# A change to a kernel

A Trainium2 kernel in raw Bass. Each change is traced through the code before it is run; then its result is given, and at the end why.

## The inputs

From the reference program:

~~~python
D_MODEL = 1024
BATCH = 1
SEQ = 1024
DEPTH = 1
CHUNK = 64
CONV_WIDTH = 3
CONV_DIM = D_MODEL // 2
CONV_GROUPS = 8
RET_HEADS = 4
RET_DIM = D_MODEL - CONV_DIM
RET_HEAD_DIM = RET_DIM // RET_HEADS
MIX_DIM = CONV_DIM + RET_DIM
IN_DIM = 3 * CONV_DIM + 4 * RET_DIM
D_FF = 4 * D_MODEL
ROPE_BASE = 10000.0
DECAY_OFFSET = 5.0
EPS = 1e-6
N_MOD = 6
A_HEADS = 8
A_HEAD_DIM = 64
A_WIDTH = A_HEADS * A_HEAD_DIM
IDX_HEADS = 4
IDX_DIM = 64
TOPK_MAX = 256
B_HEADS = 8
B_NOPE_DIM = 64
B_ROPE_DIM = 32
B_QK_DIM = B_NOPE_DIM + B_ROPE_DIM
B_V_DIM = 64
B_WIDTH = B_HEADS * B_V_DIM
Q_LORA = 256
KV_LORA = 128
ROPE_THETA = 10000.0
REL_BUCKETS = 32
REL_MAX_DIST = 128
N_BRANCHES = 2
D_FF_2 = 4 * D_MODEL
Q_BLOCK = 128
NEG_INF = -1e30
IN_SIZES = (A_WIDTH, A_HEAD_DIM, A_HEAD_DIM, IDX_HEADS * IDX_DIM, IDX_DIM, IDX_HEADS,
            Q_LORA, KV_LORA, B_ROPE_DIM, N_BRANCHES * D_MODEL)
D_IN = sum(IN_SIZES)
_drawn_inputs = setup_inputs
def setup_inputs(seed=0):
    out = dict(first_inputs(seed))
    for name, value in second_inputs(seed + 1).items():
        if name != "x":
            out[name + "_2"] = value
    return out
def setup_inputs(seed=0):
    import zlib
    import numpy as np
    out = dict(_drawn_inputs(seed))
    spreads = {}
    factors = {'b_ada': 2.948,
     'g_post_mix': 2.99,
     'g_pre_mlp': 3.041,
     'g_post_mlp': 3.231,
     'attn_norm_g_2': 6.442,
     'b_gate_2': 8.0,
     'q_latent_norm_g_2': 8.0,
     'kv_latent_norm_g_2': 8.0,
     'mlp_norm_g_2': 9.009,
     'final_norm_g_2': 7.423}
    for name, (base, spread) in spreads.items():
        noise = np.random.default_rng([zlib.crc32(name.encode()), seed]).standard_normal(out[name].shape)
        drawn = base * np.exp(spread * noise) if base else spread * noise
        out[name] = __import__('jax').numpy.asarray(drawn.astype(out[name].dtype))
    for name, factor in factors.items():
        out[name] = (out[name] * factor).astype(out[name].dtype)
    return out
~~~

## The kernel

This version passes the check below. Parts that the changes do not touch are left out, as marked.

~~~python
from contextlib import ExitStack
import numpy as np
import concourse.bass as bass
from concourse import mybir
F32 = mybir.dt.float32
F32R = mybir.dt.float32r
BF16 = mybir.dt.bfloat16
I32 = mybir.dt.int32
ALU = mybir.AluOpType
ACT = mybir.ActivationFunctionType
AX = mybir.AxisListType.X
P = 128
S = 1024
D = 1024
KC = D // P
NB = S // P
HALF = 512
# ... lines 18 to 20 left out
CONV = 4
A_HEADS, A_DIM = 8, 64
IDX_HEADS, TOPK = 4, 256
B_HEADS, B_NOPE, B_ROPE, B_QK, B_V = 8, 64, 32, 96, 64
BUCKETS = 32
# ... lines 26 to 31 stand in the diff
VEC_A = [("c", 8), ("b_ada", 48), ("g_pre_mix", 8), ("g_post_mix", 8), ("g_pre_mlp", 8), ("g_post_mlp", 8),
         ("conv_w", 12)]
VEC_B = [("attn_norm_g_2", 8), ("b_gate_2", 16), ("q_latent_norm_g_2", 2), ("kv_latent_norm_g_2", 1),
         ("mlp_norm_g_2", 8), ("final_norm_g_2", 8)]
def vec_columns():
    at, n = {}, 0
    for name, k in VEC_A + VEC_B:
        at[name] = n
        n += k
    return at
# ... lines 42 to 44 left out
def bucket_steps():
    n = np.arange(1, 4096)
    f = np.float32
    log_b = 16 + (np.log(n.astype(f) / f(16)) / f(np.log(8.0)) * f(16)).astype(np.int32)
    b = np.where(n < 16, n, np.minimum(log_b, BUCKETS - 1))
    return [-1e9] + [float(n[np.argmax(b >= k)]) for k in range(1, BUCKETS)]
def constants():
    parts = {}
    i = np.arange(P)
    parts["ident"] = np.eye(P)
    parts["ones"] = np.ones((P, 1))
    parts["eps"] = np.full((P, 1), EPS)
    half = RET_DIM // 2
    inv = np.float32(10000.0) ** (-(np.arange(half, dtype=np.float32)) / np.float32(half))
    parts["inv1"] = np.tile(inv, 2)[:, None]
    inv2 = np.float32(10000.0) ** (-np.arange(0, B_ROPE, 2, dtype=np.float32) / np.float32(B_ROPE))
    parts["inv2"] = np.tile(inv2, 8)[:, None]
    parts["sgn1"] = np.where(i < half, 1.0, -1.0)[:, None]
    parts["sgn2"] = np.where(i % B_ROPE < 16, -1.0, 1.0)[:, None]
    parts["steps"] = np.tile(np.array(bucket_steps()), STEPQ)[:, None]
    gam = 1.0 - 2.0 ** (-5.0 - np.arange(RET_HEADS))
    j = i[:, None]
    q = i[None, :]
    allowed = (j // CHUNK) <= (q // CHUNK)
# ... lines 69 to 78 stand in the diff
        for b in range(BUCKETS):
            rep[b, t * BUCKETS + b] = 1.0
# ... lines 81 to 91 stand in the diff
        at[name] = (n, a.shape[1])
        n += a.shape[1]
    return at, np.concatenate([np.asarray(a, np.float32) for a in parts.values()], axis=1).astype(np.float32)
CONST_AT, CONST = constants()
MAGIC = 1.5 * 2.0 ** 23
PI = float(np.nextafter(np.float32(np.pi), np.float32(0)))
TWO_PI = [6.28125, float(np.float32(0.0019350051879882812)), 2 * np.pi - 6.28125 - float(np.float32(0.0019350051879882812))]
GAMMA_BLOCK = [float((1.0 - 2.0 ** (-5.0 - h)) ** P) for h in range(RET_HEADS)]
def build(nc, x, positions, w_ada, w_in, w_out, w_fc1, w_fc2, positions_2, w_in_2, w_uq_2, w_ukv_2,
          w_branch_a_2, w_branch_b_2, w_out_2, w_ff1_2, w_ff2_2, rel_bias_2, vec, const, out):
    ctx = ExitStack()
    with ctx:
        def sem(name):
            return ctx.enter_context(nc.semaphore(name))
# ... lines 106 to 109 left out
        def place(name, words, dt=F32, at=None):
            n = words * 2 if dt == BF16 else words
            start = taken[0] if at is None else at
            t = nc.alloc_sbuf_tensor_at(name, [P, n], dt, offset=base + 4 * start)
            if at is None:
                taken[0] += words
            return t
        X0 = taken[0]
# ... lines 118 to 120 left out
        L0 = taken[0]
        L = place("L", KC * S, F32R)
        Y0 = taken[0]
        Y = place("Y", KC * S)
        RAW = [place(f"RAW{j}", 1024) for j in range(2)]
# ... lines 126 to 128 left out
        SC = place("SC", 16)
# ... lines 130 to 138 left out
        K0 = taken[0]
        WKW = arena_words - K0 - 16
        WK = place("WK", WKW)
        assert WKW >= 13312, WKW
        def region(name, start, words, dt=F32):
            return place(name, words, dt, at=start)
# ... lines 145 to 147 left out
        ADA = [region(f"ADA{j}", K0 + 1024 * j, S) for j in range(4)]
        ADA_H = region("ADA_H", H0, KC * S)
        ADA_L = region("ADA_L", L0, 4 * S)
        MSUM = [region(f"MSUM{j}", a, S) for j, a in enumerate([L0 + 4096, L0 + 5120, Y0 + 4096, Y0 + 5120])]
# ... lines 152 to 160 left out
        R_QR, R_KR, R_VT, R_VTOK, R_G, R_KTOK, R_QD, R_SD = [region(n, X0 + 1024 * i, S) for i, n in enumerate(
# ... lines 162 to 168 left out
        AQP = region("AQP", X0, 4 * S)
        CQB = region("CQB", X0 + 4096, 2 * S)
        CKVB = region("CKVB", X0 + 6144, S)
        AVKR = region("AVKR", X0 + 7168, S)
# ... lines 173 to 176 left out
        SCO = region("SCO", Y0, n)
        MASK_AT = {b: P * b * (b + 1) // 2 for b in range(NB)}
        MB = region("MB", Y0 + n, P * 36 // 2, BF16)
        AKB = region("AKB", Y0 + 6528, S)
        KEY, FLIP, CAND, NEXT = [region(n, Y0 + 7632 + 8 * i, 8, I32) for i, n in enumerate(["KEY", "FLIP", "CAND", "NEXT"])]
        REACH = region("REACH", Y0 + 7664, 8)
        ROOM = region("ROOM", Y0 + 7672, 8)
        IWTOK = region("IWTOK", Y0 + 7560, 32)
        NMX = region("NMX", Y0 + 7600, 8)
        RSUM = region("RSUM", Y0 + 7608, 8)
        RINV = region("RINV", Y0 + 7616, 8)
# ... lines 188 to 197 left out
        KM = region("KM", L0, 8 * S)
        VM = region("VM", K0, 4 * S)
        PB = [region(f"PB{j}", K0 + 4096 + 1024 * j, S) for j in range(2)]
        PTS = [region(f"PTS{j}", K0 + 6144 + 1024 * j, S) for j in range(2)]
        OB = region("OB", K0 + 12288, S)
        YB = region("YB", X0 + 4096, 4 * S)
        VA = region("VA", Y0, NB * A_DIM)
        AQH = region("AQH", K0 + 8192, 4 * S, F32R)
        QS = region("QS", H0, 8 * S, F32R)
# ... lines 207 to 221 stand in the diff
        GB = [region(f"GB{j}", K0 + 2048 * j, 2 * S) for j in range(4)]
        MT = region("MT", K0 + 8192, 2 * S)
        A2H = region("A2H", Y0, 8 * S, F32R)
        A2L = region("A2L", K0, 8 * S, F32R)
        F2H = region("F2H", L0, 4 * S, F32R)
        F2L = region("F2L", L0 + 4096, 4 * S, F32R)
        F2SUM = region("F2SUM", H0, 8 * S)
        RS2 = region("RS2", K0 + 12304, S)
        XG = region("XG", Y0, 8 * S)
        OT = [region(f"OT{j}", K0 + 1024 * j, S) for j in range(4)]
        PS = ctx.enter_context(nc.psum_tensor("PS", [P, 8 * HALF], F32))
        def bank(b, n=1, rows=slice(0, P)):
            return PS[rows, b * HALF:(b + n) * HALF]
# ... lines 235 to 294 left out
        s_lg, s_nm, s_exp, s_ri = sem("logits"), sem("row_max"), sem("probabilities"), sem("probability_sum_inverse")
        s_pt, s_pte, s_pv, s_oe = sem("probs_transposed"), sem("probs_t_copied"), sem("attended"), sem("attended_scaled")
        s_bt, s_bte = sem("attended_transposed"), sem("attended_t_copied")
        s_aqh, s_kparts = sem("query_high_parts"), sem("shared_keys_split")
# ... lines 299 to 305 stand in the diff
        s_fo = [sem("final_copied_by_act"), sem("final_copied_by_dve")]
        s_out = [sem(f"out_stored{j}") for j in range(4)]
        block = ctx.enter_context(nc.Block())
        ident = IDN[:, :]
# ... lines 310 to 313 left out
        steps = SC[:, 6:7]
# ... lines 315 to 379 left out
        assert M2.w % 2 == 0
        def half(t, k, e):
            return t[:, k * S + e * HALF:k * S + (e + 1) * HALF]
        Z_LO = M1.lo + 4 * GROUPS
# ... lines 384 to 389 stand in the diff
        @block.sync
        def _(sp):
            sp.dma_start(IDN[:, :], const[:, 0:P]).then_inc(s_const, 16)
            sp.dma_start(SC[:, 0:7], const[:, P:P + 7]).then_inc(s_const, 16)
# ... lines 394 to 398 left out
            sp.dma_start(TAB[0:BUCKETS, :], rel_bias_2).then_inc(s_tab, 16)
            c = CONST_AT["rep"][0]
            sp.dma_start(REP[:, :], const[:, c:c + P]).then_inc(s_tab, 16)
            for j in range(2):
                sp.dma_start(XT[:, :].rearrange("p (b d) -> p b d", b=NB)[:, :, j * HALF:(j + 1) * HALF],
                             x.rearrange("(b p) d -> p b d", p=P)[:, :, j * HALF:(j + 1) * HALF]).then_inc(s_x[j], 16)
# ... lines 405 to 408 left out
            def load_w(w, src, kc, n):
                if w >= 2:
                    sp.wait_ge(s_w, w - 1)
                sp.dma_start(k_n(RAW[w % 2], kc, n), src).then_inc(s_raw[w % 2], 16)
            for j in range(4):
                to = [ADA_H[:, 0:4 * S], ADA_H[:, 4 * S:8 * S], ADA_L[:, :], WK[:, 0:4 * S]][j]
                sp.dma_start(to.rearrange("p (k n) -> p k n", k=4),
                             w_tile(w_ada, HALF * (j % 2), 4, D * ADA_GROUPS[j // 2], D)).then_inc(s_ada_first[j], 16)
# ... lines 417 to 437 left out
            def mlp_loads(m, up, down):
                down_v = down.rearrange("(g k p) n -> g p k n", k=4, p=P)
                def group(g):
                    for i in range(8):
                        w = 8 * g + (m.w + i)
                        sp.wait_ge(s_w, w - 1)
                        if i < 4:
                            src = up.rearrange("(k p) n -> p k n", p=P)[:, :, bass.ds(512 * g + i * P, P)]
                            dst = k_n(RAW[i % 2], KC, P)
                        else:
                            src = down_v[bass.ds(g, 1), :, :, 256 * (i - 4):256 * (i - 3)].rearrange("o p k n -> (o p) k n")
                            dst = k_n(RAW[i % 2], 4, 256)
                        sp.dma_start(dst, src).then_inc(s_raw[i % 2], 16)
# ... lines 451 to 453 left out
            for i, (kind, c0) in enumerate(Z_TILES):
                w = Z0 + i
                sp.wait_ge(s_w, w - 1)
                dst = k_n(RAW[w % 2], KC, P)
# ... lines 458 to 463 left out
                for to, c, n in pieces:
                    sp.dma_start(dst[:, :, to:to + n], w_tile(w_in_2, 0, KC, c, n)).then_inc(s_raw[w % 2], 16)
# ... lines 466 to 481 left out
            def load_branch(m):
                w = BR0 + m
                sp.wait_ge(s_w, w - 1)
                src = w_branch_b_2 if m % 2 else w_branch_a_2
                sp.dma_start(k_n(RAW[w % 2], 4, 256), w_tile(src, 0, 4, 256 * (m // 2), 256)).then_inc(s_raw[w % 2], 16)
# ... lines 487 to 494 left out
            for dst, name in ((SEL, "sel"), (REACHED, "reach")):
                c, n = CONST_AT[name]
                sp.dma_start(dst[:, :], const[:, c:c + n]).then_inc(s_c4, 16)
# ... lines 498 to 525 left out
        def _(pool):
            def split(j, w, loads, n=1024, free=True):
# ... lines 528 to 544 left out
            def halves_added(u, first):
                for e in range(2):
                    for k in range(KC):
# ... lines 548 to 553 left out
                        other = ZERO[:, 0:1].to_broadcast([P, HALF]) if k == 0 else half(ACC, 0, e)
# ... lines 555 to 562 left out
            for w in range(W_OUT0 + 8):
                if w == 0:
                    add_squares(0)
                split(w % 2, w, w // 2 + 1, free=w >= 2)
                if w == 1:
                    halves_low(0, 0)
            def mlp_splits(m, before):
                def group(g, first):
                    for i in range(8):
                        split(i % 2, 8 * g + (m.w + i), 4 * g + loads(m.w + i))
                        if first and i == 1 and before is not None:
# ... lines 574 to 581 left out
            for i in range(len(Z_TILES)):
                w = Z0 + i
                split(w % 2, w, loads(w))
# ... lines 585 to 594 left out
            for w in range(BR0, MLP2):
                split(w % 2, w, loads(w))
                if w == BR0 + 1:
                    pool.wait_ge(s_tpd, 1)
                    for c in range(4):
                        hi = chunk(AQH, c)
# ... lines 601 to 614 stand in the diff
        def _(pe):
            mm = nc.tensor.matmul
            def transpose(dst, src, n=P):
                return nc.tensor.transpose(dst, src, ident[0:n, 0:n])
            def product(w, first_of=None):
# ... lines 620 to 624 left out
                for k in range(KC):
                    if first_of is not None:
                        pe.wait_ge(first_of[0], first_of[1] + k + 1)
                    for n, (wt, a) in enumerate(((hi, H), (hi, L), (lo, H))):
                        for t in range(2):
                            last = mm(bank(b + t), wt[:, k, :], a[:, k * S + t * HALF:k * S + (t + 1) * HALF],
                                      start=(k == 0 and n == 0), stop=(k == KC - 1 and n == 2))
                last.then_inc(s_mm, 1)
            def sums(r, acc, b):
                for t in range(NB):
                    last = mm(bank(b)[:, t:t + 1], acc[:, t * P:(t + 1) * P], ones, start=True, stop=True)
                last.then_inc(s_ss, 1)
            def spread(r, b):
                pe.wait_ge(s_rs, r + 1)
                for t in range(NB):
                    last = mm(bank(b, 2)[:, t * P:(t + 1) * P], RS[:, t:t + 1].to_broadcast([P, P]), ident,
# ... lines 641 to 646 left out
            mm(bank(6)[:, 0:8], REP[0:BUCKETS, :], TAB[0:BUCKETS, :], start=True, stop=True).then_inc(s_tp, 1)
# ... lines 648 to 658 left out
            def ada(g):
                pe.wait_ge(s_msum, KC * (g + 1))
                for i in range(8):
                    last = mm(bank(6)[:, 8 * g + i:8 * g + i + 1], MSUM[g if g < 2 else 2 + g % 2][:, i * P:(i + 1) * P],
# ... lines 663 to 828 left out
            for i in range(len(Z_TILES)):
# ... lines 830 to 835 left out
                if i == LATENT_SUMS:
                    for n in range(2):
                        pe.wait_ge(s_lacc, n + 1)
                        for t in range(NB):
                            last = mm(bank(6 + n)[:, t:t + 1], (RT[0] if n == 0 else IWT)[:, t * P:(t + 1) * P], ones,
# ... lines 841 to 848 left out
            for u in range(UPS):
# ... lines 850 to 855 left out
                if u < 8:
                    for k in range(2):
                        wt = WUQ[:, k * S + u * P:k * S + (u + 1) * P]
                        for t in range(2):
                            last = mm(b[:, t * HALF:(t + 1) * HALF], wt, CQB[:, k * S + t * HALF:k * S + (t + 1) * HALF],
                                      start=(k == 0), stop=(k == 1))
                elif u < 12:
                    wt = WUKV[:, P * (u - 8):P * (u - 7)]
                    for t in range(2):
                        last = mm(b[:, t * HALF:(t + 1) * HALF], wt, CKVB[:, t * HALF:(t + 1) * HALF], start=True, stop=True)
                elif u < 16:
                    wt = WUKV[:, HALF:]
                    for t in range(2):
                        tok = (2 * (u - 12) + t) * P
                        last = mm(b[:, t * HALF:(t + 1) * HALF], CKVB[:, tok:tok + P], wt, start=True, stop=True)
                else:
                    for t in range(NB):
                        last = transpose(b[:, t * A_DIM:(t + 1) * A_DIM], AVKR[0:64, t * P:(t + 1) * P], 64)
# ... lines 874 to 880 stand in the diff
                if n < 64:
                    h = ATT[n][1]
                    for c in range(0, w, HALF):
                        cw = min(HALF, w - c)
                        end = c + cw == w
                        last = mm(dst[:, c:c + cw], QM[0:B_QK, h * S + b * P:h * S + (b + 1) * P],
                                  KM[0:B_QK, h * S + c:h * S + c + cw], start=True, stop=not end)
                        if end:
                            last = mm(dst[:, w - P:w], IDB[:, :], TRB[:, :], start=False, stop=True)
                else:
                    i = n - 64
# ... lines 892 to 898 stand in the diff
                    at = slice(i * P, (i + 1) * P)
# ... lines 900 to 913 stand in the diff
                if n:
                    pe.wait_ge(s_pte, n)
                backs = sum(m <= n - 3 for m in BACK)
                if backs:
                    pe.wait_ge(s_bte, backs)
                for t in range(ATT[n][0] + 1):
                    last = transpose(bank(4, 2)[:, t * P:(t + 1) * P], PB[n % 2][:, t * P:(t + 1) * P])
                last.then_inc(s_pt, 1)
            def attend(n):
                b = ATT[n][0]
# ... lines 924 to 926 left out
                for t in range(b + 1):
                    if n < 64:
                        v = VM[:, t * HALF + ATT[n][1] * B_V:t * HALF + (ATT[n][1] + 1) * B_V]
                    else:
                        v = VA[:, t * A_DIM:(t + 1) * A_DIM]
                    last = mm(bank(6 + n % 2)[:, 0:64], PTS[n % 2][:, t * P:(t + 1) * P], v,
# ... lines 933 to 1000 left out
        def _(act):
            A = nc.scalar.activation
            def copy_out(w, dst, fn=ACT.Copy, **kw):
                act.wait_ge(s_mm, w + 1)
                return A(dst, bank(w_bank(w), 2), fn, **kw).then_inc(s_eva, 1)
            def root(r, b, n=D):
# ... lines 1007 to 1009 left out
                A(SS[:, :], bank(b)[:, 0:NB], ACT.Sqrt, bias=eps, scale=1.0 / n).then_inc(s_std, 1)
# ... lines 1011 to 1021 left out
            A(ROT_S[:, :], CT[:, :], ACT.Sin, scale=sgn1).then_inc(s_sin, 1)
            A(ROT_C[:, :], CT[:, :], ACT.Sin, scale=0.5).then_inc(s_sin, 1)
# ... lines 1024 to 1032 left out
            for w, (kind, h, _) in enumerate(W_IN):
# ... lines 1034 to 1039 left out
                elif kind == "g":
# ... lines 1041 to 1047 left out
                    A(R_KTOK[:, :], bank(6, 2), ACT.Copy, scale=DEC[:, 1024 + h:1025 + h]).then_inc(s_r_ktok, 1)
# ... lines 1049 to 1055 left out
                    A(SS[:, :], bank(6)[:, 0:NB], ACT.Sqrt, bias=eps, scale=1.0 / RET_DIM).then_inc(s_std, 1)
# ... lines 1057 to 1060 left out
            def square(n, src):
                act.wait_ge(*added(n - 2))
                A(sq_buffer(n)[:, :], src, ACT.Square).then_inc(s_sq, 1)
# ... lines 1064 to 1070 left out
            def halves(u, r, n, first_x, first):
# ... lines 1072 to 1076 left out
                def half_root(e):
                    act.wait_ge(*((a_ss, u + 1) if e == 0 else (s_ss, r + 1)))
                    act.wait_ge(*((s_rs, r) if e == 0 else (a_rs, u + 1)))
                    at = slice(4 * e, 4 * e + 4)
                    A(SS[:, at], bank(e)[:, at], ACT.Sqrt, bias=eps, scale=1.0 / D).then_inc(a_std if e == 0 else s_std, 1)
# ... lines 1082 to 1090 left out
            def mlp_act(m, hid_hi, between=None):
                def group(g, first):
                    for i in range(4):
# ... lines 1094 to 1099 left out
                        if first and between is not None and i in between:
# ... lines 1101 to 1110 left out
            def read_tile(w, pieces):
                act.wait_ge(s_mm, w + 1)
                for n, (dst, rows, kw) in enumerate(pieces):
                    src = bank(w_bank(w), 2, rows)
                    if "split" in kw:
                        src = src.rearrange("p (i q) -> p i q", q=kw.pop("split"))
                    ins = A(dst, src, kw.pop("fn", ACT.Copy), **kw)
                    ins.then_inc(s_eva if n == len(pieces) - 1 else s_act, 1)
            every = slice(0, P)
            top, low_rows = slice(0, 64), slice(64, P)
            act.wait_ge(s_xs, 32)
            for i, (kind, c0) in enumerate(Z_TILES):
                w = Z0 + i
                if kind == "iw":
                    read_tile(w, [(IWT[0:4, :], slice(0, 4), {})])
                elif kind == "iq":
                    read_tile(w, [(chunk(IQB, (c0 - IQ) // P), every, {})])
                elif kind == "akik":
                    read_tile(w, [(AKB[0:64, :], top, {}), (IKB[64:P, :], low_rows, {}), (IKB[0:64, :], low_rows, {})])
                    m = 0
                    for b in range(2, NB):
                        n = P * (b + 1)
                        for h in range(IDX_HEADS):
# ... lines 1134 to 1136 left out
                            A(RT[m % 2][:, 0:n], bank(2 + 4 * (m % 2), 2)[:, 0:n], ACT.Relu,
                              scale=float(A_DIM) ** -0.5).then_inc(s_rel, 1)
                            m += 1
                elif kind == "avkr":
                    read_tile(w, [(AVKR[:, :], every, {})])
                    act.wait_ge(s_red2, 1)
                    A(T2S[:, :], GST[0][:, :], ACT.Sin, scale=sgn2).then_inc(s_sin2, 1)
# ... lines 1144 to 1151 stand in the diff
                    read_tile(w, [(CKVB[:, :], every, {})])
                else:
                    g = i - Z_GATE
                    if g >= 2:
                        act.wait_ge(s_gs[g % 2], 16 * (g // 2))
                    else:
                        act.wait_ge(s_sin2, 3)
                    read_tile(w, [(GST[g % 2][:, :], every, {"fn": ACT.Sigmoid, "bias": vcol("b_gate_2", g)})])
# ... lines 1160 to 1164 left out
            for u in range(UPS):
                act.wait_ge(s_up, u + 1)
                b = bank(2 * (u % 4), 2)
                if u < 8:
                    A(chunk(QM, u, rows=top), b[0:64, :], ACT.Copy, scale=float(B_QK) ** -0.5).then_inc(s_upa, 1)
# ... lines 1170 to 1177 left out
                else:
                    A(VA[:, :], b[:, 0:HALF], ACT.Copy).then_inc(s_upa, 1)
            def probs_copied(n):
                act.wait_ge(s_pt, n + 1)
# ... lines 1182 to 1186 left out
                w = P * (ATT[n][0] + 1)
                A(PTS[n % 2][:, 0:w], bank(4, 2)[:, 0:w], ACT.Copy).then_inc(s_pte, 1)
            def back_copied(j):
                act.wait_ge(s_bt, j + 1)
                if j < 4:
                    A(chunk(YB, j), bank(4, 2), ACT.Copy).then_inc(s_bte, 1)
                else:
# ... lines 1194 to 1202 stand in the diff
                act.wait_ge(s_ri, n + 1)
                at = ATT[n][0] * P + (n % 2) * 64 if n < 64 else (n % 8) * 64
                A(OB[:, at:at + 64], bank(6 + n % 2)[:, 0:64], ACT.Copy, scale=RINV[:, n % 4:n % 4 + 1]).then_inc(s_oe, 1)
            for n in range(128 + 4):
                if n < 128:
                    act.wait_ge(s_nm, n + 1)
                    if n >= 2:
# ... lines 1210 to 1216 stand in the diff
                    back_copied(BACK[n - 4])
                if 0 <= n - 1 < 128:
                    probs_copied(n - 1)
                if 0 <= n - 3 < 128:
                    scaled(n - 3)
            act.wait_ge(s_bte, 12)
            for k in range(KC):
                A(chunk(H, k), chunk(YA, k) if k < 4 else chunk(YB, k - 4), ACT.Copy).then_inc(s_hi, 1)
# ... lines 1225 to 1228 left out
            for i in range(8):
                act.wait_ge(*reads(OUT0 + i))
                square(5 * KC + i, chunk(X, i))
                A(chunk(A2H, i), chunk(X, i), ACT.Copy, scale=vcol("mlp_norm_g_2", i)).then_inc(s_hi, 1)
# ... lines 1233 to 1241 left out
            for t in range(0, NB, 2):
# ... lines 1243 to 1246 left out
                A(OT[t % 4][:, :], bank(2 * ((t + 3) % 4), 2), ACT.Copy, scale=RS[:, t:t + 1]).then_inc(s_fo[0], 1)
        @block.vector
        def _(dve):
            V = nc.vector
            own = [0]
            def link(ins):
                own[0] += 1
                ins.then_inc(s_dve, 1)
                dve.wait_ge(s_dve, own[0])
# ... lines 1256 to 1258 left out
            def low(src, k, first):
                dve.wait_ge(s_hi, first + k + 1)
                V.tensor_sub(chunk(L, k), src, chunk(H, k).bitcast(F32)).then_inc(s_lo, 1)
            def reduce_angle(t, tmp, inv):
                link(V.tensor_scalar(t, t, inv, None, ALU.mult))
                link(V.tensor_scalar(tmp, t, 1.0 / (2 * np.pi), MAGIC, ALU.mult, ALU.add))
# ... lines 1265 to 1283 left out
            def weigh(n):
                g, k = n // KC, n % KC
                if n < ADA_EARLY:
                    dve.wait_ge(s_ada_first[n // 4], 16)
                    src = [ADA_H, ADA_H, ADA_L, WK][n // 4][:, (n % 8 if g == 0 else n % 4) * S:][:, 0:S]
                else:
                    dve.wait_ge(s_ada_in[n % 4], 16 * ((n - ADA_EARLY) // 4 + 1))
                    src = ADA[n % 4][:, :]
                if n:
                    dve.wait_ge(s_msum, n)
                to = MSUM[g if g < 2 else 2 + g % 2][:, :]
                if k == 0:
                    if g >= 4:
                        dve.wait_ge(s_ada, g - 1)
                    V.tensor_scalar(to, src, SILC[:, k:k + 1], None, ALU.mult).then_inc(s_msum, 1)
                else:
                    V.scalar_tensor_tensor(to, src, SILC[:, k:k + 1], to, ALU.mult, ALU.add).then_inc(s_msum, 1)
# ... lines 1301 to 1345 left out
            def rotate(w, dst, scale, done):
                src = bank(w_bank(w), 2)
                dve.wait_ge(s_mm, w + 1)
                V.scalar_tensor_tensor(R_T[:, :], src, scale, ROT_C[:, :], ALU.mult, ALU.mult).then_inc(s_rt, 1)
# ... lines 1350 to 1357 left out
                V.tensor_add(dst[:, :], R_T[:, :], R_T2[:, :]).then_inc(done, 1)
# ... lines 1359 to 1433 left out
            def residual_and_norm(u, r, gain, first_x, scale, shift, n32, first, i):
                def half_recip(e):
                    dve.wait_ge(*((a_std, u + 1) if e == 0 else (s_std, r + 2)))
                    at = slice(4 * e, 4 * e + 4)
                    V.reciprocal(RS[:, at], SS[:, at]).then_inc(a_rs if e == 0 else s_rs, 1)
# ... lines 1439 to 1460 left out
            def mlp_dve(m, acc, hid_hi, hid_lo, squares, between=None, at_last=None):
                def group(g, first, last):
# ... lines 1463 to 1472 left out
                    for c in range(4):
                        dve.wait_ge(s_mm, 8 * g + (m.w + 4 + c + 1))
                        dst = chunk(acc, 2 * c, 2)
                        if first:
                            V.tensor_copy(dst, bank(4 * (c % 2), 4)).then_inc(s_evv, 1)
                        else:
                            dve.wait_ge(s_evv, 4 * g + (m.dve + c))
                            V.tensor_tensor(dst, dst, bank(4 * (c % 2), 4), ALU.add).then_inc(s_evv, 1)
# ... lines 1481 to 1499 left out
            V.tensor_scalar(IWTOK[:, :], bank(7)[:, 0:32], float(IDX_HEADS) ** -0.5, None, ALU.mult).then_inc(s_iw, 1)
# ... lines 1501 to 1521 left out
            every = slice(0, NB - 2)
# ... lines 1523 to 1551 left out
            link(V.tensor_scalar(FLIP[:, every], REACH[:, every], TOPK - 0.5, -1.0, ALU.is_lt, ALU.mult))
            for bit in range(30, -1, -1):
                link(V.scalar_tensor_tensor(CAND[:, every], KEY[:, every], 1 << bit, FLIP[:, every], ALU.bitwise_or,
                                            ALU.bitwise_xor))
                count(ALU.is_ge)
                link(V.tensor_scalar(NEXT[:, every], REACH[:, every], TOPK - 0.5, float(1 << bit), ALU.is_ge, ALU.mult))
                link(V.tensor_tensor(KEY[:, every], KEY[:, every], NEXT[:, every], ALU.bitwise_or))
# ... lines 1559 to 1567 left out
            link(V.tensor_tensor(CAND[:, every], KEY[:, every], FLIP[:, every], ALU.bitwise_xor))
            count(ALU.is_gt)
            link(V.tensor_scalar(ROOM[:, every], REACH[:, every], -1.0, float(TOPK), ALU.mult, ALU.add))
# ... lines 1571 to 1581 left out
            V.tensor_mul(PB[0][64:96, :], AVKR[64:96, :], T2C[64:96, :]).then_inc(s_kt, 1)
            V.tensor_mul(PB[1][64:96, :], AVKR[96:P, :], T2S[96:P, :]).then_inc(s_kt, 1)
            dve.wait_ge(s_kt, 2)
            dve.wait_ge(s_mm, BR0)
            V.tensor_add(KM[64:96, 0:S], PB[0][64:96, :], PB[1][64:96, :]).then_inc(s_kr, 1)
            for h in range(B_HEADS):
# ... lines 1588 to 1590 left out
                scale = float(B_QK) ** -0.5
                V.scalar_tensor_tensor(PB[0][64:96, :], b[64:96, :], scale, T2C[64:96, :], ALU.mult, ALU.mult).then_inc(s_kt, 1)
                V.scalar_tensor_tensor(PB[1][64:96, :], b[96:P, :], scale, T2S[96:P, :], ALU.mult, ALU.mult).then_inc(s_upd, 1)
                dve.wait_ge(s_kt, 3 + h)
                dve.wait_ge(s_upd, h + 1)
                V.tensor_add(QM[64:96, h * S:(h + 1) * S], PB[0][64:96, :], PB[1][64:96, :]).then_inc(s_q, 1)
            def inverse_sum(n):
                dve.wait_ge(s_exp, n + 1)
                if n >= 4:
# ... lines 1600 to 1608 stand in the diff
                    V.tensor_scalar(STEP[i % 2][:, g * S:g * S + w], POSB[:, 0:w], THR[:, NSTEP * i + g:NSTEP * i + g + 1],
                                    None, ALU.is_le).then_inc(s_step, 1)
            TABLES_AT, KEYS_AT = 14, 52
            for n in range(128):
                if n == TABLES_AT:
                    dve.wait_ge(s_c4, 48)
                    link(V.tensor_copy(POSB[:, :], POSB[:, :].bitcast(I32)))
                    link(V.tensor_copy(SELB[:, :], SEL[:, :]))
# ... lines 1617 to 1641 stand in the diff
                if n:
                    inverse_sum(n - 1)
            inverse_sum(127)
            for k in range(KC):
                low(chunk(YA, k) if k < 4 else chunk(YB, k - 4), k, M2.hi - 3 * KC)
            for m in range(8):
# ... lines 1648 to 1650 left out
                dst = chunk(Y, 2 * (m // 2), 2)
                psum = bank(w_bank(w), 4)
                if m % 2 == 0:
                    V.tensor_mul(dst, psum, GB[m % 4][:, :]).then_inc(s_evv, 1)
                else:
                    link(V.tensor_mul(MT[:, :], psum, GB[m % 4][:, :]))
                    dve.wait_ge(s_evv, reads(w - 1)[1])
                    V.tensor_add(dst, dst, MT[:, :]).then_inc(s_evv, 1)
# ... lines 1659 to 1661 left out
            for i in range(9):
# ... lines 1663 to 1666 left out
                if i:
                    dve.wait_ge(s_hi, M2.hi - KC + i)
                    V.scalar_tensor_tensor(chunk(A2L, i - 1), chunk(X, i - 1), vcol("mlp_norm_g_2", i - 1),
                                           chunk(A2H, i - 1).bitcast(F32), ALU.mult, ALU.subtract).then_inc(s_lo, 1)
                    add_square(5 * KC + i - 1)
            def last_sum(c):
                dst = chunk(F2SUM, 2 * c, 2)
# ... lines 1674 to 1680 left out
                V.tensor_add(chunk(X, 2 * c, 2), chunk(X, 2 * c, 2), dst).then_inc(s_x2, 1)
# ... lines 1682 to 1714 left out
~~~

## The check

Each version is built for the chip and then run in the instruction-level simulator with its race detector on. The run must end, and the outputs must be finite and agree with the reference within bounds. A version can fail by a data race, a semaphore race, a deadlock, NaN or inf, wrong values, a read of memory that it has not written, or a refusal by the build. The simulator fills memory that was never written with NaN and refuses most reads of bytes that still belong to an earlier tile. The race detector takes semaphore waits and drains, with what follows from them, as order. Queue order serves between TensorE's matmuls and transposes, except in the row-tile case below; on another engine it does not order a compute instruction's write after an earlier compute instruction's read, whatever the distance. It also counts as data races, when nothing orders them, two engines on one PSUM bank and 32-partition quadrant, reads included; two matmuls from different row tiles of one tiling mode into one bank and quadrant; and two Pool instructions in which different Q7 cores both read or both write the same 16 partitions, the cores being counted from each operand's start partition. A wait on an engine's compute instruction covers its earlier compute instructions. Most reads of SBUF or PSUM bytes last written under another tensor's name are refused, padding included.

## Change 1, to the kernel above

~~~diff
--- before.py
+++ after.py
@@ -26,6 +26,7 @@
 QT = P // A_HEADS
 STEPQ = P // BUCKETS
 NSTEP = QT // STEPQ
+GROUP = A_HEADS * STEPQ
 NEG = -1e30
 HIDDEN = -3.0e38
 AQ, AK, AV, IQ, IK, IW, CQ, CKV, KR, GT = 0, 512, 576, 640, 896, 960, 964, 1220, 1348, 1380
@@ -69,10 +70,10 @@
     parts["decay"] = np.concatenate([np.where(allowed, g ** np.abs(j - q), 0.0) for g in gam], axis=1)
     parts["qdec"] = np.concatenate([np.tile(g ** (q + 1.0), (P, 1)) for g in gam], axis=1)
     parts["kdec"] = np.stack([g ** (P - 1.0 - i) for g in gam], axis=1)
-    sel = np.zeros((P, NB, A_HEADS, QT))
+    sel = np.zeros((P, NB, NSTEP, A_HEADS, STEPQ))
     for r in range(NB):
         for t in range(QT):
-            sel[r * QT + t, r, :, t] = 1.0
+            sel[r * QT + t, r, t // STEPQ, :, t % STEPQ] = 1.0
     parts["sel"] = sel.reshape(P, NB * P)
     rep = np.zeros((P, P))
     for t in range(STEPQ):
@@ -81,11 +82,10 @@
             if b:
                 rep[b - 1, t * BUCKETS + b] = -1.0
     parts["rep"] = rep
-    reach = np.zeros((P, NSTEP, A_HEADS, QT))
-    for g in range(NSTEP):
-        for t in range(STEPQ):
-            reach[t * BUCKETS:(t + 1) * BUCKETS, g, :, g * STEPQ + t] = 1.0
-    parts["reach"] = reach.reshape(P, NSTEP * P)
+    reach = np.zeros((P, A_HEADS, STEPQ))
+    for t in range(STEPQ):
+        reach[t * BUCKETS:(t + 1) * BUCKETS, :, t] = 1.0
+    parts["reach"] = reach.reshape(P, A_HEADS * STEPQ)
     parts["tri"] = np.where(i[None, :] > i[:, None], NEG, 0.0)
     at, n = {}, 0
     for name, a in parts.items():
@@ -207,15 +207,14 @@
         KHH = region("KHH", L0, S, F32R)
         KLO = region("KLO", L0 + 5120, S, F32R)
         POSB = region("POSB", Y0 + 512, S)
-        STEP = [region("STEP0", L0 + 1024, 4 * S, F32R), region("STEP1", X0, 4 * S, F32R)]
-        DHI = region("DHI", Y0 + 1536, NSTEP * P, F32R)
-        DLO = region("DLO", Y0 + 2048, NSTEP * P, F32R)
+        STEP = [region(f"STEP{j}", L0 + 1024 + 2048 * j, 2 * S, BF16) for j in range(2)]
+        DPART = [region(f"DPART{j}", Y0 + 1536 + 16 * j, 16, BF16) for j in range(3)]
         SELB = region("SELB", Y0 + 2560, 512, BF16)
         THR = region("THR", Y0 + 3072, 256)
-        DF = region("DF", Y0 + 3328, NSTEP * P)
+        DF = region("DF", Y0 + 3328, GROUP)
         YA = region("YA", K0 + 8192, 4 * S)
         SEL = region("SEL", K0 + 8192, NB * P)
-        REACHED = region("REACHED", K0 + 9216, NSTEP * P)
+        REACHED = region("REACHED", K0 + 9216, GROUP)
         REP = region("REP", K0 + 13328, P)
         TAB = region("TAB", K0 + 13456, 8)
         DLT = region("DLT", K0 + 13464, 8)
@@ -299,7 +298,7 @@
         s_aq2 = sem("last_queries_moved")
         s_c4, s_aq, s_tpd = sem("tables_in"), sem("queries_moved"), sem("tables_ready")
         s_tab, s_tp = sem("bias_table_in"), sem("bias_steps_product")
-        s_step = sem("steps")
+        s_step, s_pbz = sem("steps"), sem("probability_tails_zeroed")
         s_g = [sem(f"gates_in{j}") for j in range(4)]
         s_rs2, s_f2, s_x2 = sem("squared_reciprocal_root"), sem("down_sum_scaled"), sem("last_residual_added")
         s_fin, s_ft = sem("final_scaled"), sem("final_transposed")
@@ -384,6 +383,9 @@
         UPS = 17
         ATT = [(b, 2 * c + e) for c in range(4) for b in range(NB) for e in range(2)]
         ATT += [(b, r) for b in range(NB) for r in range(NB)]
+        def att_width(n):
+            b, r = ATT[n]
+            return P * (b + 1) if n < 64 else P * b + QT * (r + 1)
         BACK = {16 * j + 15: j for j in range(4)}
         BACK.update({64 + 8 * j + 7: 4 + j for j in range(8)})
         GATED0 = sum(OWNER[v] == "dve" for v in range(BR0))
@@ -601,14 +603,20 @@
                         nc.gpsimd.tensor_add(hi, chunk(AQP, c), ZERO[:, 0:1].to_broadcast([P, S])).then_inc(s_aqh, 1)
                     pool.wait_ge(s_aqh, 4)
                     for tiles, i0, i1, moved in ((48, 0, 48, s_aq), (64, 48, 64, s_aq2)):
+                        if tiles == 64:
+                            pool.wait_ge(s_aq, 4)
+                            for j in range(2):
+                                pool.wait_ge(s_pt, 63 + j)
+                                nc.gpsimd.memset(PB[j][:, :], 0.0).then_inc(s_pbz, 1)
+                            pool.wait_ge(s_pbz, 2)
                         pool.wait_ge(s_lg, tiles)
-                        piece = lambda t, e: t[64 * e:64 * e + 64, :].rearrange("p (i n) -> p i n", n=64)[:, i0:i1]
-                        to = QS[:, :].rearrange("p (i e n) -> p i e n", e=2, n=64)[:, i0:i1]
+                        piece = lambda t, e: t[64 * e:64 * e + 64, :].rearrange("p (i n) -> p i n", n=16)[:, 4 * i0:4 * i1]
+                        to = QS[:, :].rearrange("p (i e n) -> p i e n", e=2, n=16)[:, 4 * i0:4 * i1]
                         for e in range(2):
                             nc.gpsimd.tensor_sub(to[64:P, :, e, :], piece(AQP, e), piece(AQH, e).bitcast(F32)).then_inc(moved, 1)
                         for e in range(2):
                             zero = ZERO[64 * e:64 * e + 64, 0:1].rearrange("p (o n) -> p o n", o=1)
-                            zero = zero.broadcast_to([64, i1 - i0, 64])
+                            zero = zero.broadcast_to([64, 4 * (i1 - i0), 16])
                             nc.gpsimd.tensor_add(to[0:64, :, e, :], piece(AQH, e).bitcast(F32), zero).then_inc(moved, 1)
             mlp_splits(M2, None)
         @block.tensor
@@ -874,7 +882,7 @@
                 last.then_inc(s_up, 1)
             def logits(n):
                 b = ATT[n][0]
-                w = P * (b + 1)
+                w = att_width(n)
                 dst = bank(2 * (n % 2), 2)
                 if n >= 2:
                     pe.wait_ge(s_exp, n - 1)
@@ -892,7 +900,7 @@
                     pe.wait_ge(s_step, NSTEP * (i + 1))
                     if i == 0:
                         pe.wait_ge(s_tpd, 1)
-                        pe.wait_ge(s_kparts, 3)
+                        pe.wait_ge(s_kparts, 4)
                         pe.wait_ge(s_aq, 4)
                     if i == 48:
                         pe.wait_ge(s_aq2, 4)
@@ -900,14 +908,15 @@
                     for c in range(0, w, HALF):
                         cw = min(HALF, w - c)
                         mm(dst[:, c:c + cw], QS[:, at], KHH[:, c:c + cw], start=True, stop=False)
-                        mm(dst[:, c:c + cw], QS[0:64, at], KLO[0:64, c:c + cw], start=False, stop=False)
+                        mm(dst[:, c:c + cw], QS[:, at], KLO[:, c:c + cw], start=False, stop=False)
                         mm(dst[:, c:c + cw], SELB[:, (i % NB) * P:(i % NB + 1) * P],
                            MB[:, MASK_AT[b] + c:MASK_AT[b] + c + cw], start=False, stop=False)
-                        for g in range(NSTEP):
-                            for part in (DHI, DLO):
-                                last = mm(dst[:, c:c + cw], part[:, g * P:(g + 1) * P],
-                                          STEP[i % 2][:, g * S + c:g * S + c + cw], start=False,
-                                          stop=(g == NSTEP - 1 and part is DLO))
+                    for c in range(0, w, HALF):
+                        cw = min(HALF, w - c)
+                        for part in range(3):
+                            for g in range(NSTEP):
+                                last = mm(dst[GROUP * g:GROUP * (g + 1), c:c + cw], DPART[part][:, :],
+                                          STEP[i % 2][:, g * S + c:g * S + c + cw], start=False, stop=(part == 2))
                 last.then_inc(s_lg, 1)
             def probs_t(n):
                 pe.wait_ge(s_exp, n + 1)
@@ -1144,8 +1153,8 @@
                     A(T2C[:, :], GST[0][:, :], ACT.Sin, scale=0.5).then_inc(s_sin2, 1)
                 elif kind == "aq":
                     c = (c0 - AQ) // P
-                    read_tile(w, [(AQP[:, :].rearrange("p (i c q) -> p c i q", c=4, q=QT)[:, c], every,
-                                   {"scale": float(A_DIM) ** -0.5, "split": QT})])
+                    read_tile(w, [(AQP[:, :].rearrange("p (j c t) -> p c j t", c=4, t=STEPQ)[:, c], every,
+                                   {"scale": float(A_DIM) ** -0.5, "split": STEPQ})])
                 elif kind == "cq":
                     read_tile(w, [(chunk(CQB, (c0 - CQ) // P), every, {})])
                 elif kind == "ckv":
@@ -1194,9 +1203,9 @@
                     b = j - 4
                     if b == 0:
                         act.wait_ge(s_aq2, 4)
-                    src = bank(4, 2)[0:64, :].rearrange("p (r e c q) -> p r e c q", r=NB, c=4, e=2)
+                    src = bank(4, 2)[0:64, :].rearrange("p (j e c t) -> p j e c t", e=2, c=4, t=STEPQ)
                     for e in range(2):
-                        dst = YA[64 * e:64 * e + 64, :].rearrange("p (c b r q) -> p b r c q", c=4, b=NB, r=NB)[:, b]
+                        dst = YA[64 * e:64 * e + 64, :].rearrange("p (c b j t) -> p b j c t", c=4, b=NB, t=STEPQ)[:, b]
                         A(dst, src[:, :, e], ACT.Copy).then_inc(s_act if e == 0 else s_bte, 1)
             def scaled(n):
                 act.wait_ge(s_pv, n + 1)
@@ -1210,7 +1219,9 @@
                         act.wait_ge(s_pt, n - 1)
                     if n >= 4:
                         act.wait_ge(s_ri, n - 3)
-                    w = P * (ATT[n][0] + 1)
+                    if n in (64, 65):
+                        act.wait_ge(s_pbz, n - 63)
+                    w = att_width(n)
                     A(PB[n % 2][:, 0:w], bank(2 * (n % 2), 2)[:, 0:w], ACT.Exp, bias=NMX[:, n % 2:n % 2 + 1],
                       accum_out=RSUM[:, n % 4:n % 4 + 1]).then_inc(s_exp, 1)
                 if n - 4 in BACK:
@@ -1600,9 +1611,7 @@
                     dve.wait_ge(s_oe, n - 3)
                 V.reciprocal(RINV[:, n % 4:n % 4 + 1], RSUM[:, n % 4:n % 4 + 1]).then_inc(s_ri, 1)
             def steps_of(i):
-                w = P * (i // NB + 1)
-                if i == 1:
-                    dve.wait_ge(s_aq2, 2)
+                w = att_width(64 + i)
                 if i >= 2:
                     dve.wait_ge(s_lg, 64 + i - 1)
                 for g in range(NSTEP):
@@ -1617,25 +1626,26 @@
                     for t in range(STEPQ):
                         rows = slice(BUCKETS * t, BUCKETS * (t + 1))
                         link(V.tensor_scalar(THR[rows, :], POSB[rows, t:S:STEPQ], steps[rows, :], None, ALU.subtract))
-                    for g in range(NSTEP):
-                        at = slice(g * P, (g + 1) * P)
-                        view = lambda t: t.rearrange("p (e c q) -> p e c q", e=2, q=QT)
-                        link(V.tensor_tensor(view(DF[:, at]), view(REACHED[:, at]),
-                                             DLT[:, :].rearrange("p (c e o) -> p e c o", e=2, o=1).broadcast_to([P, 2, 4, QT]),
-                                             ALU.mult))
-                    link(V.tensor_copy(DHI[:, :], DF[:, :]))
-                    V.tensor_sub(DLO[:, :], DF[:, :], DHI[:, :].bitcast(F32)).then_inc(s_tpd, 1)
+                    view = lambda t: t[:, :].rearrange("p (e c t) -> p e c t", e=2, t=STEPQ)
+                    link(V.tensor_tensor(view(DF), view(REACHED),
+                                         DLT[:, :].rearrange("p (c e o) -> p e c o", e=2, o=1).broadcast_to([P, 2, 4, STEPQ]),
+                                         ALU.mult))
+                    for part in range(2):
+                        link(V.tensor_copy(DPART[part][:, :], DF[:, :]))
+                        link(V.tensor_tensor(DF[:, :], DF[:, :], DPART[part][:, :], ALU.subtract))
+                    V.tensor_copy(DPART[2][:, :], DF[:, :]).then_inc(s_tpd, 1)
                 if n == KEYS_AT:
                     dve.wait_ge(s_lg, 48)
                     V.tensor_copy(KHH[0:64, :], AKB[0:64, :]).then_inc(s_kparts, 1)
                     V.tensor_copy(KHH[64:P, :], AKB[0:64, :]).then_inc(s_kparts, 1)
                     dve.wait_ge(s_kparts, 2)
-                    V.tensor_sub(KLO[0:64, :], AKB[0:64, :], KHH[0:64, :].bitcast(F32)).then_inc(s_kparts, 1)
+                    for e in range(2):
+                        V.tensor_sub(KLO[64 * e:64 * e + 64, :], AKB[0:64, :], KHH[0:64, :].bitcast(F32)).then_inc(s_kparts, 1)
                     steps_of(0)
                 if n >= 64 and n + 1 < 128:
                     steps_of(n + 1 - 64)
                 dve.wait_ge(s_lg, n + 1)
-                w = P * (ATT[n][0] + 1)
+                w = att_width(n)
                 if n >= 2:
                     dve.wait_ge(s_exp, n - 1)
                 V.reduce_max(NMX[:, n % 2:n % 2 + 1], bank(2 * (n % 2), 2)[:, 0:w], AX, negate=True).then_inc(s_nm, 1)
~~~

### Trace

1. The hunks in order.
- `GROUP = 32` is added (QT=16, STEPQ=4, NSTEP=4).
- `sel` columns change from (r, head, t16) to (r, g, head, t4).
- `reach` shrinks to [128, 32].
- STEP becomes two bf16 regions at L0+1024 and L0+3072, 2048 words each. DHI/DLO become three bf16 DPART of 32 elements. DF and REACHED shrink to 32 words.
- New semaphore `s_pbz`.
- `att_width(n)`: 128b+16(r+1) for n≥64.
- Pool: two memsets of PB, and piece width 64→16.
- PE: new width, `s_kparts` wait 3→4, KLO product over 128 rows, bias matmuls into 32-partition slices.
- ACT: AQP layout (j c t), the YA copy-back layout, the `s_pbz` wait, Exp width.
- DVE: `steps_of` width, `s_aq2` wait removed, three-part split of DF, KLO written on both halves, reduce_max width.

2. Are the layouts consistent? AQP column is j·16+c·4+t, with j the token group of 4 (256 groups). The piece with n=16 and range 4·i0:4·i1 covers the same columns as before: 0..3071, then 3072..4095. QS column is j·32+e·16+c·4+t. Tile i=8b+r holds j=4i..4i+3, so the output partition is g·32+(e,c)·4+t and the token is 16i+4g+t. `sel[r*16+t, r, t//4, :, t%4]` gives that row. DF is viewed (e c t) with DLT taken as (c e)→(e, c), so the head is 2c+e. AQP's partition half e of chunk c is also head 2c+e. The copy-back reads src (j=32, e, c, t) = 32·2·4·4 = 1024 columns and writes YA (c, b, j, t) with token 128b+4j+t. All four views agree.

3. Is the THR index still right? THR column k on rows t holds the position of token 4k+t, and `NSTEP * i + g` gives token 16i+4g+t. Output group g uses STEP chunk g. DPART column (head, t) is nonzero only on rows 32t..32t+31. This matches the old per-g `reach`.

4. Does the bf16 STEP fit? 2048 words is 4096 bf16 elements, and the largest index is g·S+w = 3·1024+1024 = 4096. STEP0 spans L0+1024..3071 and STEP1 spans L0+3072..5119. KHH ends at L0+1023 and KLO starts at L0+5120, so nothing overlaps. The values 0 and 1 are exact in bf16. DPART occupies Y0+1536..1583, between POSB (ending at 1535) and SELB. Three bf16 parts carry about 24 bits.

5. Does removing `dve.wait_ge(s_aq2, 2)` expose STEP1? The old STEP1 sat on AQP at X0. The new one sits on KM words 3072..5119, heads 3 and 4. KM reads by head pair c: tiles 16..31 read heads 2 and 3, tiles 32..47 read heads 4 and 5. `steps_of(0)` follows `dve.wait_ge(s_lg, 48)`. `steps_of(1)` runs at n=64, after `s_lg ≥ 64` from trip 63. Both are ordered after the KM reads. Reuse is guarded by `s_lg ≥ 64+i-1`, which marks tile 64+i−2 as done. The removed wait is not needed.

6. Is the KLO product over 128 rows sound? Both halves are written under the name KLO. `s_kparts` counts 2 copies and 2 subtractions, so 4, and PE waits for 4. Both inputs of each subtraction start at partition 0. An output at partition 64 already occurs in the `KHH[64:P]` copy. QS rows 64..127 hold q_lo, so the product adds q_lo·k_lo, which only improves accuracy. KLO at L0+5120 is KM head 5, last read by tile 47, and the write follows `s_lg ≥ 48`.

7. Do the PSUM flags survive the loop split? For i=63, w=1024. Chunk c=0 starts bank 2, chunk c=512 starts bank 3, and each `start=True` clears only its own bank. The Trainium skill page "PSUM — Partial Sum Buffer" states that the first matmul clears the bits of one bank on the quadrants written, and that any matmul sets bits for the columns it writes. The 128-partition products set the bits on all four quadrants for columns c..c+cw, so the bias matmuls accumulate. For i=32, w=528, the second chunk has cw=16 and the same logic holds. The bias matmuls have K=128 and M=32, with outputs at partitions 0, 32, 64 and 96: column tiles in disjoint quadrants, all on row tile 0. The same page allows different column tiles into one bank at once. The Trainium skill page "TensorE: Matmul & The Clock Gate" lists 0/32/64/96 as legal tile positions and measures a 4×4 packing, although it also notes a fault in a quadrant-3 bus entry. The earlier KLO product used rows 0:64; it now uses the full array. `last` is the final matmul and matmuls complete in order, so the `s_lg` increment covers the rest.

8. Are the PB tails zero? `probs_t` still transposes b+1 full blocks. After the memsets, widths in one buffer grow monotonically: PB0 sees 16, 48, 80, 112, 144, and so on; PB1 sees 32, 64, up to 1024. Columns beyond w were never written after the memset and stay 0. The names match, since the memset writes PB[j]. Keys beyond token 16(r+1) of the block were masked causally before if MB holds the causal mask; the lines building MB are left out.

9. Are the memsets ordered? `s_pt ≥ 63` marks transposes of tile 62, the last reader of PB0, and `s_pt ≥ 64` marks tile 63 for PB1. Each transpose set waited on `s_exp`, so the Exp writes precede the memset. ACT waits `s_pbz ≥ 1` at n=64 and `≥ 2` at n=65. Both increments come from Pool in queue order, and a wait on an engine's compute instruction covers its earlier compute instructions. Neighbours on Pool: `s_aq ≥ 4` precedes the memsets and `s_pbz ≥ 2` follows them, so the cross-core rule on AQP/AQH reads is not touched. The two memsets write different buffers from partition 0.

10. Can it deadlock? Pool needs `s_pt ≥ 64`, hence `probs_t(63)`. ACT's order per trip is Exp(n), back_copied, probs_copied(n−1), scaled(n−3). `probs_t(62)` needs `s_exp ≥ 63`, `s_pte ≥ 62` (trip 62) and backs for m≤59. `probs_t(63)` needs `s_pte ≥ 63` from trip 63. Neither needs Exp(64). Exp(64) already waited `s_pt ≥ 63`, and Exp(65) waited `s_pt ≥ 64`, so PE reaches those transposes without them. `logits(64)` needs `s_aq ≥ 4`, which is posted before the new waits. PE needs `s_aq2` only at i=48. ACT needs it in `back_copied(4)` at trip 75, and Pool's path there is `s_pt ≥ 64`, then `s_lg ≥ 64`. The PE loop that orders logits, probs_t and attend is left out; the printed waits form no cycle.

11. Is the Pool rule broken inside the piece group? Four instructions run unsynchronised, with the same partition structure and cover as in the passing version. The subtractions write rows 64..127 and the adds write rows 0..63, each counted from its own start. AQH half e is read by cores 0..3 in both. No two cores share partitions.

12. The DVE split chain is linked at every step, and `DPART[2]` increments `s_tpd` after the last link. DPART and DF lie in Y0, where DHI and DF lay before, inside the same `TABLES_AT` block behind the `s_c4` wait. The `s_c4` loads keep their count, and REACHED's size 32 matches n.

13. Weighing. No traced line produces a race, a cycle or a wrong index. The riskiest new access is the Pool memset of PB, closed by `pool.wait_ge(s_pt, 63 + j)` and `act.wait_ge(s_pbz, n - 63)`. The residual risk is a refusal of the output at partition 96, which the skill lists as legal. The forecast is a pass.

Verdict before the run: it passes the check (chance of passing: 72 in 100).

### Result

The version passed the check. It also gave the right result on a Trainium2 chip.

## Why change 1 passed

A near version failed with a data race:

~~~text
RaceCondition: Serialization hazard (Pool instruction with Q7 core 0 writing SBUF partitions 64-79 then Pool instruction with Q7 core 4 writing SBUF partitions 64-79): the earlier instruction is Pool instruction #367 and engine Pool is only synchronized with Pool instructions through #365 when the current instruction issues; two Q7 cores both reading, or both writing, the same 16 SBUF partitions at the same time can corrupt data and hang the Pool engine (seen on trn2 hardware). Make the Pool engine wait for the earlier instruction's completion before it issues the current one.
Earlier instruction:
[cut]
~~~

From that version to this one:

~~~diff
--- before.py
+++ after.py
@@ -605,7 +605,9 @@
                     for tiles, i0, i1, moved in ((48, 0, 48, s_aq), (64, 48, 64, s_aq2)):
                         if tiles == 64:
+                            pool.wait_ge(s_aq, 4)
                             for j in range(2):
                                 pool.wait_ge(s_pt, 63 + j)
                                 nc.gpsimd.memset(PB[j][:, :], 0.0).then_inc(s_pbz, 1)
+                            pool.wait_ge(s_pbz, 2)
                         pool.wait_ge(s_lg, tiles)
                         piece = lambda t, e: t[64 * e:64 * e + 64, :].rearrange("p (i n) -> p i n", n=16)[:, 4 * i0:4 * i1]
~~~

The weakest place is the Pool queue around the two new `nc.gpsimd.memset(PB[j][:, :], 0.0)`. A memset starts at partition 0, so Q7 core 4 writes partitions 64-79. The `tensor_sub` into `to[64:P, :, e, :]` starts at partition 64, so core 0 writes those same partitions. The check's rule, repeated in the message, counts two cores writing the same 16 partitions as a race when nothing orders them, even across different buffers. The Trainium skill page "GPSIMD Engine Reference" states that consecutive Pool instructions are no barrier between cores.

`pool.wait_ge(s_aq, 4)` completes the two subtractions and two adds of the first group before the memsets. `pool.wait_ge(s_pbz, 2)` completes the memsets before the second group's subtractions. The near version lacked both waits. Its message has core 0 first and core 4 second, which is likely a first-group subtraction, #367, followed by the memset of `PB[0]`. Pool was synchronized only through #365, likely the last add behind `pool.wait_ge(s_aqh, 4)`. The wait on `s_pt` ahead of that memset follows TensorE progress and did not cover #367. A version missing only `s_pbz ≥ 2` was not run. By the same rule it would pair core 4 then core 0.

The `s_aq2` group reuses the core mapping of the `s_aq` group, so the old code needed no wait between them.

The trace in hindsight. Step 9 decided it by naming `s_aq ≥ 4` and `s_pbz ≥ 2`, though it tied them to "AQP/AQH reads"; the hazard is the write pair on partitions 64-79. Step 13 named the memset but closed it with `s_pt` and ACT's `s_pbz` wait, which the failing version also had.

Step 5's "heads 3 and 4" holds: STEP1 starts at L0+1024+2048 and spans 2048 words, which are KM words 3072..5119. Step 11's "AQH half e is read by cores 0..3" holds.

Steps 8 and 10 rested on left-out lines (MB, the PE loop). The chip run settles the partition-96 output doubt of step 7.

To carry over. When a Pool instruction is added, list for it and for its unsynchronized Pool neighbours which core touches each 16 partitions, counting from each operand's start partition. On Pool, a full-height write next to a write starting at partition 64 needs a wait on completion or an explicit drain between the two, even when the buffers differ; here such writes stood on both sides of the memsets.
